# A change to a kernel

A Trainium2 kernel in raw Bass. Each change is traced through the code before it is run; then its result is given, and at the end why.

## The inputs

From the reference program:

~~~python
D_MODEL = 2048
BATCH = 1
SEQ = 512
DEPTH = 1
CHUNK = 64
Q_BLOCK = 128
N_MIXERS = 3
N_HEADS = 4
HEAD_DIM = 256
ATTN_WIDTH = N_HEADS * HEAD_DIM
DIFF_QK_DIM = HEAD_DIM // 2
D_FF = -(-8 * D_MODEL // (3 * 256)) * 256
RMS_EPS = 1e-6
DIFF_EPS = 1e-5
ALIBI_MAX_EXP = 8.0
HI = lax.Precision.HIGHEST
kernel_name = "chunk_causal_hybrid_fox_stickbreak_diffattn"
_drawn_inputs = setup_inputs
def setup_inputs(seed: int = 0) -> dict:
    key = jax.random.key(seed)
    keys = jax.random.split(key, 20)
    D, H, A = D_MODEL, N_HEADS, ATTN_WIDTH
    n_fox = len(range(0, DEPTH, N_MIXERS))
    n_sb = len(range(1, DEPTH, N_MIXERS))
    n_diff = len(range(2, DEPTH, N_MIXERS))
    def nrm(i, shape, scale):
        return jax.random.normal(keys[i], shape, jnp.float32) * scale
    return {
        "x": nrm(0, (BATCH, SEQ, D), 1.0),
        "norm_mix": 1.0 + nrm(1, (DEPTH, D), 0.02),
        "fox_w_in": nrm(2, (n_fox, D, 3 * A + H), D ** -0.5),
        "fox_b_f": 2.0 + nrm(3, (n_fox, H), 0.5),
        "fox_w_out": nrm(4, (n_fox, A, D), A ** -0.5),
        "sb_w_in": nrm(5, (n_sb, D, 3 * A), D ** -0.5),
        "sb_w_out": nrm(6, (n_sb, A, D), A ** -0.5),
        "diff_w_in": nrm(7, (n_diff, D, 3 * A), D ** -0.5),
        "diff_lambda_q1": nrm(8, (n_diff, DIFF_QK_DIM), 0.1),
        "diff_lambda_k1": nrm(9, (n_diff, DIFF_QK_DIM), 0.1),
        "diff_lambda_q2": nrm(10, (n_diff, DIFF_QK_DIM), 0.1),
        "diff_lambda_k2": nrm(11, (n_diff, DIFF_QK_DIM), 0.1),
        "diff_subln": 1.0 + nrm(12, (n_diff, HEAD_DIM), 0.02),
        "diff_w_out": nrm(13, (n_diff, A, D), A ** -0.5),
        "norm_ffn": 1.0 + nrm(14, (DEPTH, D), 0.02),
        "ffn_w_gate_up": nrm(15, (DEPTH, D, 2 * D_FF), D ** -0.5),
        "ffn_w_down": nrm(16, (DEPTH, D_FF, D), D_FF ** -0.5),
        "final_norm": 1.0 + nrm(17, (D,), 0.02),
    }
def setup_inputs(seed=0):
    import zlib
    import numpy as np
    out = dict(_drawn_inputs(seed))
    spreads = {}
    factors = {'norm_mix': 4.331, 'norm_ffn': 4.0, 'final_norm': 2.822}
    for name, (base, spread) in spreads.items():
        noise = np.random.default_rng([zlib.crc32(name.encode()), seed]).standard_normal(out[name].shape)
        drawn = base * np.exp(spread * noise) if base else spread * noise
        out[name] = __import__('jax').numpy.asarray(drawn.astype(out[name].dtype))
    for name, factor in factors.items():
        out[name] = (out[name] * factor).astype(out[name].dtype)
    return out
~~~

## The kernel

This version passes the check below. Parts that the changes do not touch are left out, as marked.

~~~python
from contextlib import ExitStack
import concourse.bass as bass
from concourse import mybir
F32 = mybir.dt.float32
F32R = mybir.dt.float32r
ALU = mybir.AluOpType
ACT = mybir.ActivationFunctionType
AX = mybir.AxisListType.X
P = 128
SLAB = 2048
RAW = 3
RING = 2
BANK = 512
RMS_EPS = 1e-6
FLT_MAX = 3.4028234e38
QK, VV = 4, 2
PER_HEAD = QK + VV
PASSES = ((0, 0), (0, 1), (1, 0))
class At:
    def __init__(self, off, per=0, i=0):
        assert per % (RAW * RING) == 0
        self.off, self.per, self.i = off, per, i
        self.raw, self.ring = off % RAW, off % RING
    def count(self, more=0):
        return self.per * self.i + (self.off + more)
    def landed(self):
        return (16 * (self.per // RAW)) * self.i + 16 * (self.off // RAW + 1)
    def plus(self, j):
        return At(self.off + j, self.per, self.i)
HALF = 256
QK8 = 8
PART = 1024
G0_PARTS, G_PARTS = 26, 36
G0_PRODUCTS, G_PRODUCTS = 22, 32
G0_HIGHS, G_HIGHS = 18, 28
def counted(first, per, r, more):
    return more if r is None else per * r + (first + more)
class Unit:
    def __init__(self, r, u):
        self.r, self.u = r, u
        self.nth = u - 2 if r is None else u
        self.first = 4 + 7 * self.nth if r is None else 7 * u
    def part(self, e):
        return counted(G0_PARTS, G_PARTS, self.r, self.first + e + 1)
    def product(self, e):
        return counted(G0_PRODUCTS, G_PRODUCTS, self.r, self.first + e + 1)
    def sums(self, j):
        return counted(8, 16, self.r, 4 * self.nth + j)
    def combined(self, j):
        return counted(8, 16, self.r, 4 * self.nth + j)
    def copied(self, j):
        return counted(4, 8, self.r, 2 * self.nth + j)
    def silu(self, j):
        return 2 + 2 * self.nth + j if self.r is None else 8 * self.r + (6 + 2 * self.nth + j)
    def act(self):
        return counted(4, 4, self.r, self.u + 1)
LOADS_0 = {("B11", 2): (0, 1), ("B12", 2): (1, 1), ("B22", 2): (4, 2), ("B21", 2): (5, 2),
           ("B11", 3): (2, 2), ("B12", 3): (3, 2), ("B22", 3): (4, 3), ("B21", 3): (5, 3),
           ("gate", 0): (2, 1), ("gate", 1): (3, 1), ("up", 0): (4, 1), ("up", 1): (5, 1),
           ("down", 0): (1, 2), ("down", 1): (0, 2), ("down", 2): (4, 4), ("down", 3): (3, 3),
           ("down", 4): (5, 4), ("down", 5): (2, 3), ("down", 6): (4, 5), ("down", 7): (3, 4)}
LOADS = {("B11", 0): (0, 1), ("B12", 0): (1, 1), ("B22", 0): (4, 1), ("B21", 0): (5, 1),
# ... lines 63 to 68 left out
SLOT_LOADS = (3, 3, 3, 4, 6, 5)
def fox_layer(nc, x, norm_mix, w_in, b_f, w_out, norm_ffn, w_gu, w_down, norm_out, out):
    _, S, D = x.shape
    H = b_f.shape[1]
    A = w_out.shape[1]
    HD = A // H
    F = w_down.shape[1]
    NT, ND = S // P, D // P
    NH = HD // P
    NK = A // P
    NC = D // BANK
    OWN = (3, 2)
    G = 4
    GROUPS = F // P // G
    FFN = 3 * G
    SCALE = HD ** -0.5
    FIRST_WO = PER_HEAD * H
    FIRST_FFN = FIRST_WO + 2 * NC
    SLABS = FIRST_FFN + FFN * GROUPS
    TRI = NT * (NT + 1) // 2 * P
# ... lines 89 to 93 left out
    PT_BANKS = len(pt_cols)
# ... lines 95 to 100 left out
    with ExitStack() as ctx:
        def sb(name, shape, dt=F32):
            return ctx.enter_context(nc.sbuf_tensor(name, shape, dt))
        def sem(name):
            return ctx.enter_context(nc.semaphore(name))
        def f32(ap):
            return ap.bitcast(F32)
        with nc.sbuf_tensor("gain_out", [P, D], F32) as gain_out:
            pass
        hT = [sb(f"hT_{n}", [P, ND, S], F32R) for n in ("hi", "lo")]
        split = [sb(f"split_{n}", [P, RING, SLAB], F32R) for n in ("hi", "lo")]
        raw = sb("raw", [P, RAW, SLAB])
        oT = [sb(f"oT_{n}", [P, NK, S], F32R) for n in ("hi", "lo")]
        with ExitStack() as later:
            def over(name, cols, dt=F32):
                return later.enter_context(nc.sbuf_tensor(name, [P, cols], dt))
# ... lines 117 to 156 left out
        ps = ctx.enter_context(nc.psum_tensor("ps", [P, 8, BANK], F32))
        PROJ = (0, 1)
        PVB = (2, 3)
        GATE = PVB[0]
        SC = (4, 5, 6, 7)
        YB = ((0, 1, 7, 4), (2, 3, 5, 6))
        GU = ((2, 3), (0, 1))
        def flat(t):
            return t[:, :, :].rearrange("p a b -> p (a b)")
        h_ffn = [flat(t).rearrange("p (h k t) -> p h k t", k=ND, t=HALF) for t in hT]
        def quarter(part, h, second):
            return flat(hT[part])[:, (2 * h + second) * SLAB:(2 * h + second + 1) * SLAB]
        aT = [quarter(part, 1, 0).rearrange("p (f s) -> p f s", s=S) for part in range(2)]
        A11, A12, A22, S1, S2, S3, S4 = (
            [quarter(part, 0, 0) for part in range(2)], [quarter(part, 0, 1) for part in range(2)],
            [quarter(part, 1, 1) for part in range(2)],
            [flat(oT[part])[:, 0:SLAB] for part in range(2)], [flat(oT[part])[:, SLAB:2 * SLAB] for part in range(2)],
            [s3[part][:, :] for part in range(2)], [split[part][:, 1, :] for part in range(2)])
        A21 = [quarter(part, 1, 0) for part in range(2)]
        SEVEN = ((A11, 0), (S1, 1), (S2, 0), (S4, 2), (S3, 0), (A12, 3), (A22, 0))
        def bank_of(u, which):
            return (PROJ + PVB)[(u + which) % 4]
        def slot(n):
            return flat(raw)[:, n * PART:(n + 1) * PART]
        def ring(part, n):
            return split[part][:, 0, (n % 2) * PART:(n % 2 + 1) * PART]
        def parts(r, more):
            return counted(G0_PARTS, G_PARTS, r, more)
        def products_done(r, more):
            return counted(G0_PRODUCTS, G_PRODUCTS, r, more)
        def highs(r, more):
            return counted(G0_HIGHS, G_HIGHS, r, more)
        def y_before(r):
            return NT * NC if r is None else NT * NC * r + 2 * NT * NC
        def n_unit_parts(r):
            return G0_HIGHS if r is None else G_HIGHS
        def place(r, name, i):
            return (LOADS_0 if r is None else LOADS)[name, i]
        def wait_loaded(eng, r, name, i):
            n, nth_load = place(r, name, i)
            eng.wait_ge(part_in[n], 16 * nth_load if r is None else (16 * SLOT_LOADS[n]) * r
                        + 16 * (SLOT_LOADS_0[n] + nth_load))
        def units(r):
            return [Unit(r, u) for u in range(2 if r is None else 0, G)]
        x_in = [sem(f"x_in{i}") for i in range(NT)]
        gain_in = sem("gain_in")
        wf_in = sem("wf_in")
# ... lines 204 to 208 left out
        lo_ready = sem("lo_ready")
# ... lines 210 to 250 left out
        t_hi = sem("t_hi")
        t_lo = sem("t_lo")
        highs_read = sem("highs_read")
        product = sem("product")
        s_sum = sem("s_sum")
        s_hi = sem("s_hi")
        s_lo = sem("s_lo")
# ... lines 258 to 261 left out
        silu_done = sem("silu_done")
        a_done = sem("a_done")
        a_hi = sem("a_hi")
        a_ready = sem("a_ready")
        block = ctx.enter_context(nc.Block())
        def tmp_row(tb):
            return tmp[:, :, :].rearrange("p a b -> p (a b)")[:, p_at[tb]:p_at[tb] + (tb + 1) * P]
# ... lines 269 to 280 left out
        DOWN = [(cb, tb) for cb in range(NC) for tb in range(NT)]
        LAST_DOWN = DOWN[:NT * (NC - 2)] + [(2, 0), (2, 1), (3, 0), (3, 1), (2, 2), (3, 2), (2, 3), (3, 3)]
        def nth(cb, tb, last=True):
# ... lines 284 to 307 left out
        def wait_used(eng, at):
            n = at.off
            if n < FIRST_WO:
                eng.wait_ge(slab_used, at.per * at.i + (n + 1))
            elif n < FIRST_FFN:
                cb, second = divmod(n - FIRST_WO, 2)
                if second:
                    eng.wait_ge(y_done, NT * (cb + 1))
                else:
                    eng.wait_ge(slab_used, FIRST_WO + cb + 1)
            else:
                eng.wait_ge(slab_used, FIRST_WO + NC + (n - FIRST_FFN) + 1)
        LAST_RAW, LAST_RING = (0, 2, 1, 0), (1, 0, 1, 0)
        LAST_LANDED = (16 * 13, 16 * 12, 16 * 12, 16 * 14)
        LAST = FIRST_FFN + 2
# ... lines 323 to 325 left out
        def _(sp):
# ... lines 327 to 357 left out
            def load_part(r, name, i):
                n, _ = place(r, name, i)
                if name == "down":
                    cb, second = divmod(i, 2)
                    k = 2 * second if r is None else G * r + (G + 2 * second)
                    source = w_down_v[:, bass.ds(k, 2), cb * BANK:(cb + 1) * BANK]
                    view = slot(n).rearrange("p (k n) -> p k n", n=BANK)
                else:
                    if r is None and name in ("gate", "up"):
                        up, second, u = name == "up", i, 1
                    else:
                        up, second, u = name in ("B12", "B22"), name in ("B21", "B22"), i
                    col = u * P + up * F if r is None else (G * P) * r + (G * P + u * P + up * F)
                    source = w_gu_v[:, QK8 * second:QK8 * second + QK8, bass.ds(col, P)]
                    view = slot(n).rearrange("p (k n) -> p k n", n=P)
                sp.dma_start(view, source).then_inc(part_in[n], 16)
            def load_units(r):
                every = units(r)
                if r is None:
                    sp.wait_ge(lo_ready, FIRST_FFN)
                    load_part(r, "gate", 0)
                    load_part(r, "gate", 1)
                    sp.wait_ge(lo_ready, FIRST_FFN + 1)
                    load_part(r, "up", 0)
                    load_part(r, "up", 1)
                    sp.wait_ge(lo_ready, FIRST_FFN + 2)
                    load_part(r, "B11", 2)
                    load_part(r, "B12", 2)
                    for n, (name, u) in enumerate((("B11", 3), ("B12", 3), ("B22", 2), ("B21", 2))):
                        sp.wait_ge(t_lo, n + 1)
                        load_part(r, name, u)
                else:
                    for n, name, u in ((1, "B12", 0), (2, "B11", 0), (5, "B21", 0), (6, "B11", 1), (7, "B22", 0),
                                       (8, "B12", 1)):
                        sp.wait_ge(t_lo, parts(r, n - 8))
                        load_part(r, name, u)
                for at in every[:-1]:
# ... lines 395 to 460 left out
            def step(ins):
                nonlocal steps
                steps += 1
                ins.then_inc(var_step, 1)
                pool.wait_ge(var_step, steps)
# ... lines 466 to 502 left out
        CONSTS = 10
        @block.scalar
        def _(act):
# ... lines 506 to 648 left out
                                         scale=rstd[:, tb:tb + 1]).then_inc(out_act, 1)
            def part_hi(r, n, source):
                if n >= 2:
                    if n - 2 < n_unit_parts(r):
                        act.wait_ge(highs_read, highs(r, n - 1))
                    elif n % 2 == 0:
                        act.wait_ge(product, products_done(r, n_unit_parts(r) + (n - n_unit_parts(r)) // 2))
                    else:
                        act.wait_ge(y_done, y_before(r) + NT * ((n - n_unit_parts(r)) // 2))
                elif r is None:
                    wait_used(act, At(FIRST_FFN))
                elif n == 0:
                    act.wait_ge(product, products_done(r, 0))
                else:
                    act.wait_ge(y_done, y_before(r))
                nc.scalar.activation(ring(0, n), source, ACT.Copy).then_inc(t_hi, 1)
            def plain_hi(r, n, name, i):
                wait_loaded(act, r, name, i)
                part_hi(r, n, slot(place(r, name, i)[0]))
            def sum_hi(at, e):
                act.wait_ge(t_sum, at.sums((0, 1, 2, 0, 3, 0, 4)[e]))
                part_hi(at.r, at.first + e, slot(place(at.r, "B12" if e == 4 else "B11", at.u)[0]))
            def down_hi(r, i):
                plain_hi(r, n_unit_parts(r) + i, "down", i)
            def copy_q(at, j):
                act.wait_ge(product, at.product(j))
                act.wait_ge(combined, at.combined(0))
                nc.scalar.activation(qq[:, j * HALF:(j + 1) * HALF], ps[:, bank_of(at.u, j), 0:HALF],
                                     ACT.Copy).then_inc(q_copied, 1)
            def gate_one(at):
                act.wait_ge(combined, at.combined(4))
                nc.scalar.activation(ga[:, 0:HALF], ga[:, 0:HALF], ACT.Silu).then_inc(silu_done, 1)
            def gate_two(at):
                act.wait_ge(product, at.product(6))
                nc.scalar.activation(ga[:, HALF:S], ps[:, bank_of(at.u, 0), 0:HALF], ACT.Silu).then_inc(silu_done, 1)
            def act_hi(r, f, source):
                act.wait_ge(a_done, counted(4, 4, r, f + 1))
                nc.scalar.activation(aT[0][:, f, :], source, ACT.Copy).then_inc(a_hi, 1)
            def unit(at, before, then):
                if before:
                    gate_two(before)
                sum_hi(at, 2)
                copy_q(at, 0)
                if before:
                    act_hi(at.r, before.u, ga[:, :])
                plain_hi(at.r, at.first + 3, "B22", at.u)
                copy_q(at, 1)
                sum_hi(at, 4)
                plain_hi(at.r, at.first + 5, "B21", at.u)
                sum_hi(at, 6)
                if then:
                    plain_hi(at.r, then.first, "B11", then.u)
                elif is_last(at.r):
                    last_hi(0)
                else:
                    down_hi(at.r, 0)
                gate_one(at)
                if then:
                    sum_hi(then, 1)
                elif not is_last(at.r):
                    down_hi(at.r, 1)
# ... lines 710 to 715 left out
            def group(r, following):
                all_units(r)
                at = units(r)[-1]
                gate_two(at)
                act_hi(r, at.u, ga[:, :])
                for i in range(2, 2 * NC):
                    down_hi(r, i)
                plain_hi(following, 0, "B11", 0)
                sum_hi(Unit(following, 0), 1)
# ... lines 725 to 733 left out
            def sum_piece(i):
                c = slice(i * S, (i + 1) * S)
                act.wait_ge(s_sum, 6 * i + 3)
                nc.scalar.activation(S1[0][:, c], sy[:], ACT.Copy).then_inc(s_hi, 1)
                act.wait_ge(s_sum, 6 * i + 5)
                nc.scalar.activation(S2[0][:, c], sy[:], ACT.Copy).then_inc(s_hi, 1)
                act.wait_ge(s_sum, 6 * i + 6)
                act.wait_ge(s_lo, 3 * i + 2)
                nc.scalar.activation(S3[0][:, c], qq[:], ACT.Copy).then_inc(s_hi, 1)
            def fourth_piece(i):
                act.wait_ge(s_sum, 24 + 3 * i + 3)
                if i == 0:
                    wait_used(act, At(FIRST_FFN + 1))
                nc.scalar.activation(S4[0][:, i * S:(i + 1) * S], qq[:], ACT.Copy).then_inc(s_hi, 1)
            for i in range(3):
                sum_piece(i)
            plain_hi(None, 0, "gate", 0)
            plain_hi(None, 1, "gate", 1)
            sum_piece(3)
            wait_used(act, At(FIRST_FFN))
            nc.scalar.activation(ga[:], ps[:, GU[0][0], :], ACT.Silu).then_inc(silu_done, 1)
            plain_hi(None, 2, "up", 0)
            fourth_piece(0)
            plain_hi(None, 3, "up", 1)
            act.wait_ge(product, 2)
            nc.scalar.activation(cc[:], ps[:, GU[1][0], :], ACT.Silu).then_inc(silu_done, 1)
            fourth_piece(1)
            plain_hi(None, 4, "B11", 2)
            fourth_piece(2)
            fourth_piece(3)
            sum_hi(Unit(None, 2), 1)
            act.wait_ge(product, 4)
            act.wait_ge(s_lo, 12)
            act_hi(None, 0, ga[:])
            act_hi(None, 1, cc[:])
            group(None, 0)
# ... lines 770 to 785 left out
        def _(dve):
# ... lines 787 to 959 left out
            def part_lo(r, n, source):
                dve.wait_ge(t_hi, parts(r, n + 1))
                if n >= 2:
                    if n - 2 < n_unit_parts(r):
                        dve.wait_ge(product, products_done(r, n - 1))
                    elif n % 2 == 0:
                        dve.wait_ge(product, products_done(r, n_unit_parts(r) + (n - n_unit_parts(r)) // 2))
                    else:
                        dve.wait_ge(y_done, y_before(r) + NT * ((n - n_unit_parts(r)) // 2))
                elif r is None:
                    wait_used(dve, At(FIRST_FFN))
                elif n == 0:
                    dve.wait_ge(product, products_done(r, 0))
                else:
                    dve.wait_ge(y_done, y_before(r))
                nc.vector.tensor_tensor(ring(1, n), source, f32(ring(0, n)), ALU.subtract).then_inc(t_lo, 1)
            def named_lo(r, n, name, i):
                part_lo(r, n, slot(place(r, name, i)[0]))
            def unit_lo(at, e):
                named_lo(at.r, at.first + e, ("B11", "B11", "B11", "B22", "B12", "B21", "B11")[e], at.u)
            def down_lo(r, i):
                named_lo(r, n_unit_parts(r) + i, "down", i)
            def sum_of(at, into, other):
                x1, x2 = (slot(place(at.r, name, at.u)[0]) for name in (into, other))
                nc.vector.tensor_tensor(x1, x1, x2, ALU.add).then_inc(t_sum, 1)
            def first_sum(at):
                dve.wait_ge(t_lo, at.part(0))
                wait_loaded(dve, at.r, "B12", at.u)
                sum_of(at, "B11", "B12")
            def second_sum(at):
                dve.wait_ge(t_lo, at.part(1))
                wait_loaded(dve, at.r, "B22", at.u)
                sum_of(at, "B11", "B22")
            def combine(at, out, j, in0, in1, op):
                nc.vector.tensor_tensor(out, in0, in1, op).then_inc(combined, 1)
            def bank(at, which):
                return ps[:, bank_of(at.u, which), 0:HALF]
            def act_out(r, f, count):
                dve.wait_ge(silu_done, count)
                nc.vector.tensor_tensor(ga[:], ga[:], cc[:], ALU.mult).then_inc(a_done, 1)
            def act_lo(r, f, source):
                dve.wait_ge(a_hi, counted(4, 4, r, f + 1))
                nc.vector.tensor_tensor(aT[1][:, f, :], source, f32(aT[0][:, f, :]),
                                        ALU.subtract).then_inc(a_ready, 1)
            def unit(at, before, then):
                unit_lo(at, 1)
                second_sum(at)
                if before:
                    act_out(at.r, before.u, before.silu(2))
                unit_lo(at, 2)
                if before:
                    act_lo(at.r, before.u, ga[:])
                elif at.r is None:
                    act_lo(None, 0, ga[:])
                    act_lo(None, 1, cc[:])
                    dve.wait_ge(a_ready, 2)
                unit_lo(at, 3)
                dve.wait_ge(t_sum, at.sums(2))
                sum_of(at, "B12", "B22")
                dve.wait_ge(q_copied, at.copied(2))
                dve.wait_ge(product, at.product(2))
                dve.wait_ge(a_done, counted(4, 4, at.r, at.u))
                nc.vector.tensor_tensor(cc[:, 0:HALF], qq[:, HALF:2 * HALF], bank(at, 0),
                                        ALU.subtract).then_inc(combined, 1)
                unit_lo(at, 4)
                dve.wait_ge(product, at.product(3))
                dve.wait_ge(combined, at.combined(1))
                nc.vector.tensor_tensor(cc[:, 0:HALF], bank(at, 2), cc[:, 0:HALF], ALU.add).then_inc(combined, 1)
# ... lines 1028 to 1050 left out
            def group(r, following):
                all_units(r)
                at = units(r)[-1]
                down_lo(r, 1)
                act_out(r, at.u, at.silu(2))
                act_lo(r, at.u, ga[:])
                for cb in range(NC):
                    if cb < NC - 1:
                        down_lo(r, 2 * cb + 2)
                    else:
                        unit_lo(Unit(following, 0), 0)
                        first_sum(Unit(following, 0))
                    for tb in range(NT):
                        add(y_before(r) + nth(cb, tb, last=False), cb, SC[tb], tb)
                    if cb < NC - 1:
                        down_lo(r, 2 * cb + 3)
# ... lines 1067 to 1070 left out
            def step(out, in0, in1, op):
                nc.vector.tensor_tensor(out, in0, in1, op).then_inc(s_sum, 1)
            def low(out, source, hi, count):
                dve.wait_ge(s_hi, count)
                nc.vector.tensor_tensor(out, source, hi, ALU.subtract).then_inc(s_lo, 1)
            def sum_piece(i):
                c = slice(i * S, (i + 1) * S)
                if i:
                    dve.wait_ge(s_lo, 3 * i - 1)
                step(sy[:], f32(A22[0][:, c]), f32(A22[1][:, c]), ALU.add)
                if i:
                    third_low(i - 1)
                    dve.wait_ge(s_lo, 3 * i)
                step(qq[:], f32(A21[0][:, c]), f32(A21[1][:, c]), ALU.add)
                dve.wait_ge(s_sum, 6 * i + 2)
                step(sy[:], qq[:], sy[:], ALU.subtract)
                step(sz[:], f32(A11[0][:, c]), f32(A11[1][:, c]), ALU.add)
                low(S1[1][:, c], sy[:], f32(S1[0][:, c]), 3 * i + 1)
                dve.wait_ge(s_sum, 6 * i + 4)
                dve.wait_ge(s_lo, 3 * i + 1)
                step(sy[:], sy[:], sz[:], ALU.subtract)
                step(qq[:], sz[:], qq[:], ALU.subtract)
                low(S2[1][:, c], sy[:], f32(S2[0][:, c]), 3 * i + 2)
            def third_low(i):
                c = slice(i * S, (i + 1) * S)
                low(S3[1][:, c], qq[:], f32(S3[0][:, c]), 3 * i + 3)
            def fourth_piece(i):
                c = slice(i * S, (i + 1) * S)
                dve.wait_ge(s_lo, 12 + i)
                step(qq[:], f32(A12[0][:, c]), f32(A12[1][:, c]), ALU.add)
                dve.wait_ge(s_sum, 24 + 3 * i + 1)
                step(qq[:], qq[:], f32(S2[0][:, c]), ALU.add)
                dve.wait_ge(s_sum, 24 + 3 * i + 2)
                step(qq[:], qq[:], f32(S2[1][:, c]), ALU.add)
                low(S4[1][:, c], qq[:], f32(S4[0][:, c]), 12 + i + 1)
            dve.wait_ge(hT_done, 4 * NT * 2)
            for i in range(3):
                sum_piece(i)
            named_lo(None, 0, "gate", 0)
            named_lo(None, 1, "gate", 1)
            sum_piece(3)
            third_low(3)
            dve.wait_ge(silu_done, 1)
            wait_used(dve, At(FIRST_FFN + 1))
            nc.vector.tensor_tensor(ga[:], ps[:, GU[0][1], :], ga[:], ALU.mult).then_inc(a_done, 1)
            named_lo(None, 2, "up", 0)
            fourth_piece(0)
            named_lo(None, 3, "up", 1)
            fourth_piece(1)
            unit_lo(Unit(None, 2), 0)
            first_sum(Unit(None, 2))
            fourth_piece(2)
            fourth_piece(3)
            dve.wait_ge(silu_done, 2)
            dve.wait_ge(product, 4)
            nc.vector.tensor_tensor(cc[:], ps[:, GU[1][1], :], cc[:], ALU.mult).then_inc(a_done, 1)
            group(None, 0)
            with dve.Fori(0, GROUPS - 2) as r:
                group(r, r + 1)
# ... lines 1130 to 1140 left out
        def _(pe):
            def products(bank, stationary, moving, tiles, first=True, last=True):
                for t in tiles:
                    for sp, mp in PASSES:
                        ins = nc.tensor.matmul(bank, stationary(sp, t), moving(mp, t),
                                               start=first and t == tiles[0] and (sp, mp) == PASSES[0],
                                               stop=last and t == tiles[-1] and (sp, mp) == PASSES[-1])
                return ins
# ... lines 1149 to 1158 left out
            ALL = slice(0, S)
            EARLY, LATE = slice(0, S // 2), slice(S // 2, S)
# ... lines 1161 to 1296 left out
            def early(at, bank, h, tiles=range(ND)):
                pe.wait_ge(lo_ready, at.count(1))
                return products(ps[:, bank, h * HALF:(h + 1) * HALF], lambda part, k: slab(split, at, part, k, P),
                                lambda part, k: h_ffn[part][:, h, k, :], tiles, first=tiles[0] == 0,
                                last=tiles[-1] == ND - 1)
            def plain_part(n, bank, second):
                pe.wait_ge(t_hi, n + 1)
                out = ps[:, bank, :].rearrange("p (h t) -> p h t", t=HALF)
                for k in range(QK8):
                    for part in range(2):
                        ins = nc.tensor.matmul(out, ring(0, n)[:, k * P:(k + 1) * P], h_ffn[part][:, :, QK8 * second + k, :],
                                               start=second == 0 and k == 0 and part == 0, stop=False)
                ins.then_inc(highs_read, 1)
                pe.wait_ge(t_lo, n + 1)
                for k in range(QK8):
                    ins = nc.tensor.matmul(out, ring(1, n)[:, k * P:(k + 1) * P], h_ffn[0][:, :, QK8 * second + k, :],
                                           start=False, stop=second == 1 and k == QK8 - 1)
                ins.then_inc(product, 1)
            def half_product(at, e):
                tokens, which = SEVEN[e]
                n = at.first + e
                out = ps[:, bank_of(at.u, which), 0:HALF]
                fresh = which or e == 0
                pe.wait_ge(t_hi, at.part(e))
                for k in range(QK8):
                    for part in range(2):
                        ins = nc.tensor.matmul(out, ring(0, n)[:, k * P:(k + 1) * P],
                                               tokens[part][:, k * HALF:(k + 1) * HALF],
                                               start=bool(fresh) and k == 0 and part == 0, stop=False,
                                               skip_group_check=True)
                ins.then_inc(highs_read, 1)
                pe.wait_ge(t_lo, at.part(e))
                for k in range(QK8):
                    ins = nc.tensor.matmul(out, ring(1, n)[:, k * P:(k + 1) * P],
                                           tokens[0][:, k * HALF:(k + 1) * HALF],
                                           start=False, stop=k == QK8 - 1, skip_group_check=True)
                ins.then_inc(product, 1)
            def unit(at):
                first = at.r is None and at.nth == 0
                if first:
                    pe.wait_ge(silu_done, 1)
                else:
                    pe.wait_ge(q_copied, at.copied(0))
                half_product(at, 0)
                if first:
                    pe.wait_ge(a_done, 1)
                    pe.wait_ge(s_lo, 12)
                else:
                    pe.wait_ge(combined, at.combined(-2))
                half_product(at, 1)
                pe.wait_ge(q_copied, at.copied(1))
                half_product(at, 2)
                if first:
                    pe.wait_ge(silu_done, 2)
                    pe.wait_ge(s_lo, 16)
                else:
                    pe.wait_ge(combined, at.combined(0))
                half_product(at, 3)
                pe.wait_ge(combined, at.combined(1))
                half_product(at, 4)
                if first:
                    pe.wait_ge(a_done, 2)
                else:
                    pe.wait_ge(silu_done, at.silu(0))
                half_product(at, 5)
                pe.wait_ge(combined, at.combined(3))
                half_product(at, 6)
# ... lines 1364 to 1366 left out
            def down(r, cb, second, tb):
                n = n_unit_parts(r) + 2 * cb + second
                return products(ps[:, SC[tb], :], lambda part, k: aT[part][:, k, tb * P:(tb + 1) * P],
                                lambda part, k: ring(part, n)[:, (k - 2 * second) * BANK:(k - 2 * second + 1) * BANK],
                                [2 * second, 2 * second + 1], first=second == 0, last=second == 1)
            def group(r):
                for at in units(r):
                    unit(at)
                for cb in range(NC):
                    for second in range(2):
                        pe.wait_ge(t_lo, parts(r, n_unit_parts(r) + 2 * cb + second + 1))
                        if cb == 0:
                            pe.wait_ge(a_ready, counted(4, 4, r, 2 * second + 2))
                        for tb in range(NT):
                            if second == 0:
                                bank_free(r, cb, tb)
                            ins = down(r, cb, second, tb)
                            if second:
                                ins.then_inc(y_done, 1)
                        if second == 0:
                            ins.then_inc(product, 1)
# ... lines 1388 to 1393 left out
            pe.wait_ge(hT_done, 4 * NT * 2)
            early(at, GU[0][0], 1).then_inc(slab_used, 1)
            early(at.plus(1), GU[0][1], 1).then_inc(slab_used, 1)
            for n in range(4):
                plain_part(n, GU[1][n // 2], n % 2)
            group(None)
            with pe.Fori(0, GROUPS - 2) as r:
                group(r)
# ... lines 1402 to 1422 left out
_INS = ["x", "norm_mix", "fox_w_in", "fox_b_f", "fox_w_out", "norm_ffn", "ffn_w_gate_up", "ffn_w_down", "final_norm"]
def kernel(**inputs):
# ... lines 1425 to 1430 left out
    for name in _INS:
        a = _np.ascontiguousarray(inputs[name])
        arrays[f"in_{name}_dram"] = a
        args.append(nc.dram_tensor(f"in_{name}_dram", a.shape, _mybir.dt.from_np(a.dtype), kind="ExternalInput").ap())
    shape = tuple(inputs["x"].shape)
    args.append(nc.dram_tensor("out_0_dram", shape, _mybir.dt.float32, kind="ExternalOutput").ap())
# ... lines 1437 to 1440 left out
~~~

## The check

Each version is built for the chip and then run in the instruction-level simulator with its race detector on. The run must end, and the outputs must be finite and agree with the reference within bounds. A version can fail by a data race, a semaphore race, a deadlock, NaN or inf, wrong values, a read of memory that it has not written, or a refusal by the build. The simulator fills memory that was never written with NaN and refuses most reads of bytes that still belong to an earlier tile.

## Change 1, to the kernel above

~~~diff
--- before.py
+++ after.py
@@ -30,33 +30,34 @@
 HALF = 256
 QK8 = 8
 PART = 1024
-G0_PARTS, G_PARTS = 26, 36
-G0_PRODUCTS, G_PRODUCTS = 22, 32
-G0_HIGHS, G_HIGHS = 18, 28
+PLAIN = 3
+G0_PARTS, G_PARTS = 23, 36
+G0_PRODUCTS, G_PRODUCTS = 19, 32
+G0_HIGHS, G_HIGHS = 15, 28
 def counted(first, per, r, more):
     return more if r is None else per * r + (first + more)
 class Unit:
     def __init__(self, r, u):
         self.r, self.u = r, u
-        self.nth = u - 2 if r is None else u
-        self.first = 4 + 7 * self.nth if r is None else 7 * u
+        self.nth = u - PLAIN if r is None else u
+        self.first = 8 + 7 * self.nth if r is None else 7 * u
     def part(self, e):
         return counted(G0_PARTS, G_PARTS, self.r, self.first + e + 1)
     def product(self, e):
         return counted(G0_PRODUCTS, G_PRODUCTS, self.r, self.first + e + 1)
     def sums(self, j):
-        return counted(8, 16, self.r, 4 * self.nth + j)
+        return counted(4, 16, self.r, 4 * self.nth + j)
     def combined(self, j):
-        return counted(8, 16, self.r, 4 * self.nth + j)
+        return counted(4, 16, self.r, 4 * self.nth + j)
     def copied(self, j):
-        return counted(4, 8, self.r, 2 * self.nth + j)
+        return counted(2, 8, self.r, 2 * self.nth + j)
     def silu(self, j):
-        return 2 + 2 * self.nth + j if self.r is None else 8 * self.r + (6 + 2 * self.nth + j)
+        return PLAIN + 2 * self.nth + j if self.r is None else 8 * self.r + (PLAIN + 2 + 2 * self.nth + j)
     def act(self):
         return counted(4, 4, self.r, self.u + 1)
-LOADS_0 = {("B11", 2): (0, 1), ("B12", 2): (1, 1), ("B22", 2): (4, 2), ("B21", 2): (5, 2),
+LOADS_0 = {("plain", 0): (2, 1), ("plain", 1): (3, 1), ("plain", 2): (4, 1), ("plain", 3): (5, 1),
+           ("plain", 4): (0, 1), ("plain", 5): (1, 1), ("plain", 6): (4, 2), ("plain", 7): (5, 2),
            ("B11", 3): (2, 2), ("B12", 3): (3, 2), ("B22", 3): (4, 3), ("B21", 3): (5, 3),
-           ("gate", 0): (2, 1), ("gate", 1): (3, 1), ("up", 0): (4, 1), ("up", 1): (5, 1),
            ("down", 0): (1, 2), ("down", 1): (0, 2), ("down", 2): (4, 4), ("down", 3): (3, 3),
            ("down", 4): (5, 4), ("down", 5): (2, 3), ("down", 6): (4, 5), ("down", 7): (3, 4)}
 LOADS = {("B11", 0): (0, 1), ("B12", 0): (1, 1), ("B22", 0): (4, 1), ("B21", 0): (5, 1),
@@ -174,12 +175,14 @@
             [s3[part][:, :] for part in range(2)], [split[part][:, 1, :] for part in range(2)])
         A21 = [quarter(part, 1, 0) for part in range(2)]
         SEVEN = ((A11, 0), (S1, 1), (S2, 0), (S4, 2), (S3, 0), (A12, 3), (A22, 0))
-        def bank_of(u, which):
-            return (PROJ + PVB)[(u + which) % 4]
+        def bank_of(at, which):
+            return (PROJ + PVB)[((0 if at.r is None else at.u) + which) % 4]
         def slot(n):
             return flat(raw)[:, n * PART:(n + 1) * PART]
-        def ring(part, n):
-            return split[part][:, 0, (n % 2) * PART:(n % 2 + 1) * PART]
+        third = slot(0)[:, 0:S]
+        def ring(r, part, n):
+            at = (n + G0_PARTS) % 2 if r is None else n % 2
+            return split[part][:, 0, at * PART:(at + 1) * PART]
         def parts(r, more):
             return counted(G0_PARTS, G_PARTS, r, more)
         def products_done(r, more):
@@ -197,7 +200,7 @@
             eng.wait_ge(part_in[n], 16 * nth_load if r is None else (16 * SLOT_LOADS[n]) * r
                         + 16 * (SLOT_LOADS_0[n] + nth_load))
         def units(r):
-            return [Unit(r, u) for u in range(2 if r is None else 0, G)]
+            return [Unit(r, u) for u in range(PLAIN if r is None else 0, G)]
         x_in = [sem(f"x_in{i}") for i in range(NT)]
         gain_in = sem("gain_in")
         wf_in = sem("wf_in")
@@ -363,8 +366,8 @@
                     source = w_down_v[:, bass.ds(k, 2), cb * BANK:(cb + 1) * BANK]
                     view = slot(n).rearrange("p (k n) -> p k n", n=BANK)
                 else:
-                    if r is None and name in ("gate", "up"):
-                        up, second, u = name == "up", i, 1
+                    if name == "plain":
+                        up, second, u = i % 4 >= 2, i % 2, 1 + i // 4
                     else:
                         up, second, u = name in ("B12", "B22"), name in ("B21", "B22"), i
                     col = u * P + up * F if r is None else (G * P) * r + (G * P + u * P + up * F)
@@ -374,18 +377,16 @@
             def load_units(r):
                 every = units(r)
                 if r is None:
-                    sp.wait_ge(lo_ready, FIRST_FFN)
-                    load_part(r, "gate", 0)
-                    load_part(r, "gate", 1)
-                    sp.wait_ge(lo_ready, FIRST_FFN + 1)
-                    load_part(r, "up", 0)
-                    load_part(r, "up", 1)
-                    sp.wait_ge(lo_ready, FIRST_FFN + 2)
-                    load_part(r, "B11", 2)
-                    load_part(r, "B12", 2)
-                    for n, (name, u) in enumerate((("B11", 3), ("B12", 3), ("B22", 2), ("B21", 2))):
-                        sp.wait_ge(t_lo, n + 1)
-                        load_part(r, name, u)
+                    for part in range(3):
+                        sp.wait_ge(lo_ready, FIRST_FFN + part)
+                        load_part(r, "plain", 2 * part)
+                        load_part(r, "plain", 2 * part + 1)
+                    for n, name, i in ((1, "B11", 3), (2, "B12", 3), (3, "plain", 6), (4, "plain", 7),
+                                       (6, "down", 0), (7, "B22", 3), (8, "B21", 3)):
+                        sp.wait_ge(t_lo, n)
+                        load_part(r, name, i)
+                    sp.wait_ge(a_ready, PLAIN)
+                    load_part(r, "down", 1)
                 else:
                     for n, name, u in ((1, "B12", 0), (2, "B11", 0), (5, "B21", 0), (6, "B11", 1), (7, "B22", 0),
                                        (8, "B12", 1)):
@@ -649,6 +650,8 @@
                                          scale=rstd[:, tb:tb + 1]).then_inc(out_act, 1)
             def part_hi(r, n, source):
                 if n >= 2:
+                    if r is None and n < 9:
+                        act.wait_ge(t_lo, n - 1)
                     if n - 2 < n_unit_parts(r):
                         act.wait_ge(highs_read, highs(r, n - 1))
                     elif n % 2 == 0:
@@ -661,7 +664,7 @@
                     act.wait_ge(product, products_done(r, 0))
                 else:
                     act.wait_ge(y_done, y_before(r))
-                nc.scalar.activation(ring(0, n), source, ACT.Copy).then_inc(t_hi, 1)
+                nc.scalar.activation(ring(r, 0, n), source, ACT.Copy).then_inc(t_hi, 1)
             def plain_hi(r, n, name, i):
                 wait_loaded(act, r, name, i)
                 part_hi(r, n, slot(place(r, name, i)[0]))
@@ -673,14 +676,14 @@
             def copy_q(at, j):
                 act.wait_ge(product, at.product(j))
                 act.wait_ge(combined, at.combined(0))
-                nc.scalar.activation(qq[:, j * HALF:(j + 1) * HALF], ps[:, bank_of(at.u, j), 0:HALF],
+                nc.scalar.activation(qq[:, j * HALF:(j + 1) * HALF], ps[:, bank_of(at, j), 0:HALF],
                                      ACT.Copy).then_inc(q_copied, 1)
             def gate_one(at):
                 act.wait_ge(combined, at.combined(4))
                 nc.scalar.activation(ga[:, 0:HALF], ga[:, 0:HALF], ACT.Silu).then_inc(silu_done, 1)
             def gate_two(at):
                 act.wait_ge(product, at.product(6))
-                nc.scalar.activation(ga[:, HALF:S], ps[:, bank_of(at.u, 0), 0:HALF], ACT.Silu).then_inc(silu_done, 1)
+                nc.scalar.activation(ga[:, HALF:S], ps[:, bank_of(at, 0), 0:HALF], ACT.Silu).then_inc(silu_done, 1)
             def act_hi(r, f, source):
                 act.wait_ge(a_done, counted(4, 4, r, f + 1))
                 nc.scalar.activation(aT[0][:, f, :], source, ACT.Copy).then_inc(a_hi, 1)
@@ -690,7 +693,9 @@
                 sum_hi(at, 2)
                 copy_q(at, 0)
                 if before:
-                    act_hi(at.r, before.u, ga[:, :])
+                    act_hi(at.r, at.u - 1, ga[:, :])
+                elif at.r is None:
+                    act_hi(None, 2, third)
                 plain_hi(at.r, at.first + 3, "B22", at.u)
                 copy_q(at, 1)
                 sum_hi(at, 4)
@@ -745,25 +750,31 @@
                 if i == 0:
                     wait_used(act, At(FIRST_FFN + 1))
                 nc.scalar.activation(S4[0][:, i * S:(i + 1) * S], qq[:], ACT.Copy).then_inc(s_hi, 1)
-            for i in range(3):
-                sum_piece(i)
-            plain_hi(None, 0, "gate", 0)
-            plain_hi(None, 1, "gate", 1)
-            sum_piece(3)
+            sum_piece(0)
+            plain_hi(None, 0, "plain", 0)
+            plain_hi(None, 1, "plain", 1)
+            sum_piece(1)
+            plain_hi(None, 2, "plain", 2)
+            sum_piece(2)
             wait_used(act, At(FIRST_FFN))
             nc.scalar.activation(ga[:], ps[:, GU[0][0], :], ACT.Silu).then_inc(silu_done, 1)
-            plain_hi(None, 2, "up", 0)
+            sum_piece(3)
             fourth_piece(0)
-            plain_hi(None, 3, "up", 1)
+            plain_hi(None, 3, "plain", 3)
             act.wait_ge(product, 2)
             nc.scalar.activation(cc[:], ps[:, GU[1][0], :], ACT.Silu).then_inc(silu_done, 1)
             fourth_piece(1)
-            plain_hi(None, 4, "B11", 2)
+            plain_hi(None, 4, "plain", 4)
             fourth_piece(2)
+            plain_hi(None, 5, "plain", 5)
             fourth_piece(3)
-            sum_hi(Unit(None, 2), 1)
-            act.wait_ge(product, 4)
-            act.wait_ge(s_lo, 12)
+            plain_hi(None, 6, "plain", 6)
+            plain_hi(None, 7, "plain", 7)
+            act.wait_ge(product, 6)
+            nc.scalar.activation(third, ps[:, GU[0][0], :], ACT.Silu).then_inc(silu_done, 1)
+            plain_hi(None, 8, "B11", 3)
+            sum_hi(Unit(None, 3), 1)
+            act.wait_ge(product, 8)
             act_hi(None, 0, ga[:])
             act_hi(None, 1, cc[:])
             group(None, 0)
@@ -972,7 +983,7 @@
                     dve.wait_ge(product, products_done(r, 0))
                 else:
                     dve.wait_ge(y_done, y_before(r))
-                nc.vector.tensor_tensor(ring(1, n), source, f32(ring(0, n)), ALU.subtract).then_inc(t_lo, 1)
+                nc.vector.tensor_tensor(ring(r, 1, n), source, f32(ring(r, 0, n)), ALU.subtract).then_inc(t_lo, 1)
             def named_lo(r, n, name, i):
                 part_lo(r, n, slot(place(r, name, i)[0]))
             def unit_lo(at, e):
@@ -993,10 +1004,17 @@
             def combine(at, out, j, in0, in1, op):
                 nc.vector.tensor_tensor(out, in0, in1, op).then_inc(combined, 1)
             def bank(at, which):
-                return ps[:, bank_of(at.u, which), 0:HALF]
+                return ps[:, bank_of(at, which), 0:HALF]
             def act_out(r, f, count):
                 dve.wait_ge(silu_done, count)
                 nc.vector.tensor_tensor(ga[:], ga[:], cc[:], ALU.mult).then_inc(a_done, 1)
+            def plain_out(f, into):
+                dve.wait_ge(silu_done, f + 1)
+                if f:
+                    dve.wait_ge(product, 4 * f)
+                else:
+                    wait_used(dve, At(FIRST_FFN + 1))
+                nc.vector.tensor_tensor(into, ps[:, GU[f % 2][1], :], into, ALU.mult).then_inc(a_done, 1)
             def act_lo(r, f, source):
                 dve.wait_ge(a_hi, counted(4, 4, r, f + 1))
                 nc.vector.tensor_tensor(aT[1][:, f, :], source, f32(aT[0][:, f, :]),
@@ -1006,14 +1024,18 @@
                 second_sum(at)
                 if before:
                     act_out(at.r, before.u, before.silu(2))
+                elif at.r is None:
+                    plain_out(2, third)
+                    act_lo(None, 0, ga[:])
                 unit_lo(at, 2)
                 if before:
-                    act_lo(at.r, before.u, ga[:])
+                    act_lo(at.r, at.u - 1, ga[:])
                 elif at.r is None:
-                    act_lo(None, 0, ga[:])
                     act_lo(None, 1, cc[:])
                     dve.wait_ge(a_ready, 2)
                 unit_lo(at, 3)
+                if at.r is None:
+                    act_lo(None, 2, third)
                 dve.wait_ge(t_sum, at.sums(2))
                 sum_of(at, "B12", "B22")
                 dve.wait_ge(q_copied, at.copied(2))
@@ -1096,34 +1118,34 @@
                 low(S3[1][:, c], qq[:], f32(S3[0][:, c]), 3 * i + 3)
             def fourth_piece(i):
                 c = slice(i * S, (i + 1) * S)
+                into = qq[:]
                 dve.wait_ge(s_lo, 12 + i)
-                step(qq[:], f32(A12[0][:, c]), f32(A12[1][:, c]), ALU.add)
+                step(into, f32(A12[0][:, c]), f32(A12[1][:, c]), ALU.add)
                 dve.wait_ge(s_sum, 24 + 3 * i + 1)
-                step(qq[:], qq[:], f32(S2[0][:, c]), ALU.add)
+                step(into, into, f32(S2[0][:, c]), ALU.add)
                 dve.wait_ge(s_sum, 24 + 3 * i + 2)
-                step(qq[:], qq[:], f32(S2[1][:, c]), ALU.add)
+                step(into, into, f32(S2[1][:, c]), ALU.add)
+            def fourth_low(i):
+                c = slice(i * S, (i + 1) * S)
                 low(S4[1][:, c], qq[:], f32(S4[0][:, c]), 12 + i + 1)
             dve.wait_ge(hT_done, 4 * NT * 2)
-            for i in range(3):
-                sum_piece(i)
-            named_lo(None, 0, "gate", 0)
-            named_lo(None, 1, "gate", 1)
+            sum_piece(0)
+            named_lo(None, 0, "plain", 0)
+            named_lo(None, 1, "plain", 1)
+            sum_piece(1)
+            sum_piece(2)
+            named_lo(None, 2, "plain", 2)
             sum_piece(3)
             third_low(3)
-            dve.wait_ge(silu_done, 1)
-            wait_used(dve, At(FIRST_FFN + 1))
-            nc.vector.tensor_tensor(ga[:], ps[:, GU[0][1], :], ga[:], ALU.mult).then_inc(a_done, 1)
-            named_lo(None, 2, "up", 0)
-            fourth_piece(0)
-            named_lo(None, 3, "up", 1)
-            fourth_piece(1)
-            unit_lo(Unit(None, 2), 0)
-            first_sum(Unit(None, 2))
-            fourth_piece(2)
-            fourth_piece(3)
-            dve.wait_ge(silu_done, 2)
-            dve.wait_ge(product, 4)
-            nc.vector.tensor_tensor(cc[:], ps[:, GU[1][1], :], cc[:], ALU.mult).then_inc(a_done, 1)
+            plain_out(0, ga[:])
+            for i in range(4):
+                fourth_piece(i)
+                named_lo(None, 3 + i, "plain", 3 + i)
+                fourth_low(i)
+            plain_out(1, cc[:])
+            named_lo(None, 7, "plain", 7)
+            unit_lo(Unit(None, 3), 0)
+            first_sum(Unit(None, 3))
             group(None, 0)
             with dve.Fori(0, GROUPS - 2) as r:
                 group(r, r + 1)
@@ -1301,45 +1323,49 @@
                                 last=tiles[-1] == ND - 1)
             def plain_part(n, bank, second):
                 pe.wait_ge(t_hi, n + 1)
+                if n == 4:
+                    pe.wait_ge(silu_done, 1)
+                if n == 6:
+                    pe.wait_ge(a_done, 1)
                 out = ps[:, bank, :].rearrange("p (h t) -> p h t", t=HALF)
                 for k in range(QK8):
                     for part in range(2):
-                        ins = nc.tensor.matmul(out, ring(0, n)[:, k * P:(k + 1) * P], h_ffn[part][:, :, QK8 * second + k, :],
+                        ins = nc.tensor.matmul(out, ring(None, 0, n)[:, k * P:(k + 1) * P], h_ffn[part][:, :, QK8 * second + k, :],
                                                start=second == 0 and k == 0 and part == 0, stop=False)
                 ins.then_inc(highs_read, 1)
                 pe.wait_ge(t_lo, n + 1)
                 for k in range(QK8):
-                    ins = nc.tensor.matmul(out, ring(1, n)[:, k * P:(k + 1) * P], h_ffn[0][:, :, QK8 * second + k, :],
+                    ins = nc.tensor.matmul(out, ring(None, 1, n)[:, k * P:(k + 1) * P], h_ffn[0][:, :, QK8 * second + k, :],
                                            start=False, stop=second == 1 and k == QK8 - 1)
                 ins.then_inc(product, 1)
             def half_product(at, e):
                 tokens, which = SEVEN[e]
                 n = at.first + e
-                out = ps[:, bank_of(at.u, which), 0:HALF]
+                out = ps[:, bank_of(at, which), 0:HALF]
                 fresh = which or e == 0
                 pe.wait_ge(t_hi, at.part(e))
                 for k in range(QK8):
                     for part in range(2):
-                        ins = nc.tensor.matmul(out, ring(0, n)[:, k * P:(k + 1) * P],
+                        ins = nc.tensor.matmul(out, ring(at.r, 0, n)[:, k * P:(k + 1) * P],
                                                tokens[part][:, k * HALF:(k + 1) * HALF],
                                                start=bool(fresh) and k == 0 and part == 0, stop=False,
                                                skip_group_check=True)
                 ins.then_inc(highs_read, 1)
                 pe.wait_ge(t_lo, at.part(e))
                 for k in range(QK8):
-                    ins = nc.tensor.matmul(out, ring(1, n)[:, k * P:(k + 1) * P],
+                    ins = nc.tensor.matmul(out, ring(at.r, 1, n)[:, k * P:(k + 1) * P],
                                            tokens[0][:, k * HALF:(k + 1) * HALF],
                                            start=False, stop=k == QK8 - 1, skip_group_check=True)
                 ins.then_inc(product, 1)
             def unit(at):
-                first = at.r is None and at.nth == 0
+                first = at.r is None
                 if first:
-                    pe.wait_ge(silu_done, 1)
+                    pe.wait_ge(silu_done, 2)
                 else:
                     pe.wait_ge(q_copied, at.copied(0))
                 half_product(at, 0)
                 if first:
-                    pe.wait_ge(a_done, 1)
+                    pe.wait_ge(a_done, 2)
                     pe.wait_ge(s_lo, 12)
                 else:
                     pe.wait_ge(combined, at.combined(-2))
@@ -1347,7 +1373,7 @@
                 pe.wait_ge(q_copied, at.copied(1))
                 half_product(at, 2)
                 if first:
-                    pe.wait_ge(silu_done, 2)
+                    pe.wait_ge(silu_done, 3)
                     pe.wait_ge(s_lo, 16)
                 else:
                     pe.wait_ge(combined, at.combined(0))
@@ -1355,7 +1381,7 @@
                 pe.wait_ge(combined, at.combined(1))
                 half_product(at, 4)
                 if first:
-                    pe.wait_ge(a_done, 2)
+                    pe.wait_ge(a_done, 3)
                 else:
                     pe.wait_ge(silu_done, at.silu(0))
                 half_product(at, 5)
@@ -1367,7 +1393,7 @@
             def down(r, cb, second, tb):
                 n = n_unit_parts(r) + 2 * cb + second
                 return products(ps[:, SC[tb], :], lambda part, k: aT[part][:, k, tb * P:(tb + 1) * P],
-                                lambda part, k: ring(part, n)[:, (k - 2 * second) * BANK:(k - 2 * second + 1) * BANK],
+                                lambda part, k: ring(r, part, n)[:, (k - 2 * second) * BANK:(k - 2 * second + 1) * BANK],
                                 [2 * second, 2 * second + 1], first=second == 0, last=second == 1)
             def group(r):
                 for at in units(r):
@@ -1394,8 +1420,8 @@
             pe.wait_ge(hT_done, 4 * NT * 2)
             early(at, GU[0][0], 1).then_inc(slab_used, 1)
             early(at.plus(1), GU[0][1], 1).then_inc(slab_used, 1)
-            for n in range(4):
-                plain_part(n, GU[1][n // 2], n % 2)
+            for n in range(8):
+                plain_part(n, GU[(n // 4 + 1) % 2][n // 2 % 2], n % 2)
             group(None)
             with pe.Fori(0, GROUPS - 2) as r:
                 group(r)
~~~

### Trace

1. Hunks in order.
   - Constants and `Unit`: PLAIN = 3. Group 0 has 23 parts, 19 products and 15 highs; sums/combined base is 4, copied 2, silu PLAIN.
   - `LOADS_0`: eight "plain" parts over raw slots 0-5.
   - `bank_of(at, which)`: group 0's unit starts at bank 0. `ring(r, part, n)` gets a group 0 parity shift. New name `third = slot(0)[:, 0:S]`.
   - SP: new load order, with waits on `t_lo` and `a_ready`.
   - ACT: `part_hi` waits on `t_lo` for n < 9; the order of sum pieces, plain parts and Silu changes; `act.wait_ge(s_lo, 12)` goes.
   - DVE: `plain_out`, `fourth_low`, `act_lo(None, 2, third)`, new order.
   - PE: eight plain parts, waits for n == 4 and n == 6, thresholds of the first unit.

2. Counts. Parts: 8 plain + 7 + 8 down = 23. Products: 8 + 7 + NC (4) = 19. Highs: 8 + 7 = 15. Silu: 3 plain + `gate_one` + `gate_two` = 5, and group r starts at PLAIN + 2 = 5. `a_done`: 3 + 1 = 4. One unit gives 4 sums, 4 combined, 2 copied. Loads per slot: 2, 2, 3, 4, 5, 4, as in the old table, so the unprinted `SLOT_LOADS_0` still fits. Counts agree.

3. Raw slot reuse on SP. `t_lo` 1 frees slot 2 (plain 0) for B11; 2 frees slot 3 for B12; 3 frees slot 4 for plain 6; 4 frees slot 5 for plain 7; 6 frees slot 1 (plain 5) for down 0; 7 frees slot 4 for B22; 8 frees slot 5 for B21. Each lo waits `t_hi` n + 1, so ACT's read is done as well. The rest of `load_units` is left out; with one unit `every[:-1]` is empty, which leaves room for down 0 and down 1 here.

4. Is `third` safe in slot 0? Plain 4 lands there; ACT waits for that load. ACT's Silu into `third` follows `product` 6 (parts 4 and 5, hence `t_lo` 5). Readers are `plain_out(2, third)`, `act_hi(None, 2, third)` after `a_done` 3, and `act_lo(None, 2, third)`, which brings `a_ready` to 3. Down 1 loads slot 0 only after `sp.wait_ge(a_ready, PLAIN)`. Closed at that line. The bytes are fp32 SBUF, legal for both engines.

5. Ring parity. Group 0 part n uses half (n + 23) % 2: part 0 half 1, part 21 half 0, part 22 half 1. Group r = 0 part 0 takes half 0 after `products_done(0, 0)` = 19, the product that ends part 21. Part 1 takes half 1 after `y_done`, which ends part 22. The alternation holds.

6. Does hi part n overwrite a high half that DVE still reads? For n = 2..8, `act.wait_ge(t_lo, n - 1)` covers part n - 2. For n = 9, `t_sum` 1 follows `dve.wait_ge(t_lo, at.part(0))` = 9. For n = 10, `t_sum` 2 follows `t_lo` 10, which also serves n = 11. Later unit parts follow unchanged text.

7. `n_unit_parts` is now 15, odd, while `part_hi` and `part_lo` still branch on `n % 2`. Is a down part under-waited? Part 17 reuses part 15's half and takes the `y_done` branch: y_before + NT, the end of part 16, stronger than needed. Part 18 takes the `product` branch: 15 + 1 = 16, only the end of part 15, though it reuses part 16's half. That wait alone is too weak. However, ACT and DVE each issued part 17 before and already waited y_before + NT. Parts 19/20 repeat it with 2·NT, 21/22 with 3·NT. The odd part's wait covers the even part after it.
   Do these stronger waits hang? PE finishes part 16 with `t_lo` 17 and `a_ready` 4, both ahead of part 17. For part 19, PE needs lo 17 and 18 and the adds of cb 0; DVE issues lo 17, the adds, lo 18, then lo 19. No cycle in the printed loop; `add` and `bank_free` are partly left out.

8. Early sequence, by hand. ACT: piece 0, hi 0, hi 1, piece 1, hi 2, piece 2, Silu, piece 3, fourth 0, hi 3. DVE: piece 0, lo 0, lo 1, pieces 1 and 2, lo 2, piece 3, `plain_out(0)`, fourth 0, lo 3, `fourth_low(0)`. Fourth 0's hi needs `s_sum` 27, produced before lo 3. Lo 3 needs `t_hi` 4 and `product` 2. `fourth_low(0)` needs `s_hi` 13. Middle: hi 5 needs `t_lo` 4; lo 5 needs `product` 4. Last: hi 7 needs `t_lo` 6; lo 7 needs `product` 6. Each fourth piece waits `s_lo` 12 + i before rewriting `qq`. It advances.

9. PSUM. Parts 0-3 use banks 0 and 1; parts 4-7 use 2 and 3. Part 4 starts bank 2 after `silu_done` 1, part 6 starts bank 3 after `a_done` 1. The unit's bank 0 waits `silu_done` 2, bank 1 `a_done` 2, bank 2 `silu_done` 3, bank 3 `a_done` 3. Each matches that bank's last reader, which matters because the Trainium skill states that two engines on one bank and quadrant collide with an error rather than stall.
   At the hand-over both units start at bank 0, so the rotation repeats rather than advances. `q_copied` 2 alone would not free bank 0 from `gate_two`. PE first passes `a_ready` 4 for the down products; that follows `act_out` at silu 5, hence `gate_two` and the combines. Closed.

10. Removed `act.wait_ge(s_lo, 12)`. `act_hi(None, 0, ga)` overwrites A21, which pieces and plain parts read. ACT's piece 3 waits `s_sum` 24, and `act.wait_ge(product, 8)` ends every plain part's read. PE still waits `s_lo` 12 and 16 before S1 and S4. Nothing is exposed.

11. First unit on DVE: lo 9, second sum, `plain_out(2)`, `act_lo(0)`, lo 10, `act_lo(1)`, lo 11, `act_lo(2)`. ACT issues `act_hi(0)`, `act_hi(1)`, hi 10, `copy_q(0)`, `act_hi(2)`, hi 11, so `a_hi` 1, 2, 3 each come ahead of their waits. `cc` is rewritten after `a_ready` 2. SP has issued B22 and B21 before it blocks on `a_ready` 3. No cycle.

12. ACT's Silu into `ga` now precedes piece 3. If `sy` or `sz` shared bytes with `ga`, DVE's piece 3 would race with it; formerly `s_sum` 24 and `s_lo` 11 stood before that Silu. The allocations of `ga`, `sy` and `sz` are left out, so this stays open.

13. The printed lines order every new access. The riskiest is the ring reuse at odd `n_unit_parts`, closed by the stronger `y_done` wait taken one part earlier on the same engine; next is `third`, closed by the `a_ready` wait. The residual doubt is the unseen layout of `ga`, which would show as a data race. The forecast is a pass.

Verdict before the run: it passes the check (chance of passing: 72 in 100).

### Result

The version passed the check. It also gave the right result on a Trainium2 chip.

## Why change 1 passed

A near version failed with a data race:

~~~text
RaceCondition: Single-core race (core 0)
WRITE(split_hi) without proper synchronization with prior op READ(split_hi) which is DVE instruction #293, but this WRITE is only synchronized with DVE instructions through #291.
Prior Instruction I-2208 : DVE TensorTensor wait:S[product]>=4 out=[dt.float32r@split_lo_set:[[4096, 128], [1, 1024]]] in=[dt.float32@raw_set+1024:[[6144, 128], [1, 1024]], dt.float32@split_hi_set:[[4096, 128], [1, 1024]]] op=AluOpType.subtract  update:S[t_lo]++1
[cut]
~~~

From that version to this one (the hunks that bear on the fault; 10 others are left out):

~~~diff
--- before.py
+++ after.py
@@ -648,4 +651,6 @@
             def part_hi(r, n, source):
                 if n >= 2:
+                    if r is None and n < 9:
+                        act.wait_ge(t_lo, n - 1)
                     if n - 2 < n_unit_parts(r):
                         act.wait_ge(highs_read, highs(r, n - 1))
@@ -762,11 +767,10 @@
             plain_hi(None, 4, "plain", 4)
             fourth_piece(2)
+            plain_hi(None, 5, "plain", 5)
             fourth_piece(3)
-            plain_hi(None, 5, "plain", 5)
             plain_hi(None, 6, "plain", 6)
             plain_hi(None, 7, "plain", 7)
             act.wait_ge(product, 6)
-            act.wait_ge(s_lo, 16)
-            nc.scalar.activation(sy[:], ps[:, GU[0][0], :], ACT.Silu).then_inc(silu_done, 1)
+            nc.scalar.activation(third, ps[:, GU[0][0], :], ACT.Silu).then_inc(silu_done, 1)
             plain_hi(None, 8, "B11", 3)
             sum_hi(Unit(None, 3), 1)
@@ -1134,18 +1138,10 @@
             sum_piece(3)
             third_low(3)
-            plain_out(0, ga)
-            named_lo(None, 3, "plain", 3)
-            fourth_piece(0)
-            fourth_piece(1)
-            fourth_low(0)
-            named_lo(None, 4, "plain", 4)
-            fourth_piece(2)
-            fourth_low(1)
-            fourth_piece(3)
-            fourth_low(2)
-            named_lo(None, 5, "plain", 5)
-            fourth_low(3)
-            plain_out(1, cc)
-            named_lo(None, 6, "plain", 6)
+            plain_out(0, ga[:])
+            for i in range(4):
+                fourth_piece(i)
+                named_lo(None, 3 + i, "plain", 3 + i)
+                fourth_low(i)
+            plain_out(1, cc[:])
             named_lo(None, 7, "plain", 7)
             unit_lo(Unit(None, 3), 0)
~~~

The place most exposed is the reuse of the high half of the ring. `part_lo` makes DVE read `ring(r, 0, n)` as well as the raw slot, while `act.wait_ge(highs_read, highs(r, n - 1))` shows only that PE has read part n - 2. The rule, from the code and the message: ACT needs DVE's progress too. `act.wait_ge(t_lo, n - 1)` gives it.

The near version lacked that line. Its message names a DVE read with `product`>=4 from `raw_set+1024`. That is lo 5: `products_done(None, 4)` and slot 1, "plain" 5. Its half is (5 + 23) % 2 = 0, so the writer, which is not printed, is likely hi 7. ACT's last DVE wait before it was `s_sum` 36 in `fourth_piece(3)`. There DVE ran the last step, `fourth_low(2)`, then lo 5, which fits #291 against #293.

The new DVE order also puts lo 5 before `fourth_piece(3)`, so hi 7 is covered twice. Hi 8 rests on `t_lo` 7 alone: `product` 6 implies only lo 5, and it reuses part 6's half.

In the original kernel the sum waits did this: `s_sum` 21 before hi 2, 27 before hi 3, 30 before hi 4, each issued on DVE behind the lo in question.

The trace in hindsight. The forecast was right, and step 6 decided it: it asked whether DVE still reads the high half and closed it with `t_lo`. Its counts hold: 9 for part 9, and 10 for parts 10 and 11.

Step 13 is false in "The printed lines order every new access": step 12 had just left the earlier Silu into `ga` open, because the allocations are not printed. Step 13 also ranks the odd `n_unit_parts` first, while the near version's fault was the reuse in step 6.

Step 6 dismisses later parts with "follow unchanged text"; steps 7 and 12 rest partly on left-out lines. The simulator run and the stated chip result settle the `ga` doubt for this version.

To carry over. When plain parts and sum pieces are reordered around a two-half ring, check that the writer waits for every reader of the half: here DVE's subtract as well as PE's matmuls.
